# A change to a kernel

A Trainium2 kernel in raw Bass. Each change is traced through the code before it is run; then its result is given, and at the end why.

## The inputs

From the reference program:

~~~python
D_MODEL = 1024
BATCH = 1
SEQ = 256
DEPTH = 2
GRID_W = 64
CTX_LEN = 256
CHUNK = 128
NORM_EPS = 1e-6
ROPE_BASE = 10000.0
NEG_INF = -1e30
RET_HEADS = 4
RET_DK = 128
RET_DV = 256
RET_QK_W = RET_HEADS * RET_DK
RET_V_W = RET_HEADS * RET_DV
SSM_HEADS = 16
SSM_HEAD_DIM = 64
SSM_GROUPS = 2
SSM_STATE = 128
SSM_CONV = 3
SSM_INNER = SSM_HEADS * SSM_HEAD_DIM
SSM_BC_W = SSM_GROUPS * SSM_STATE
SSM_XBC_W = SSM_INNER + 2 * SSM_BC_W
ATT_HEADS = 8
ATT_KV_HEADS = 2
ATT_HEAD_DIM = 128
ATT_WINDOW = 128
ATT_BLOCK = 128
ATT_Q_W = ATT_HEADS * ATT_HEAD_DIM
ATT_KV_W = ATT_KV_HEADS * ATT_HEAD_DIM
N_BRANCH = 3
BRANCH_W = RET_V_W
D_FF = 2816
N_EXPERTS = 8
TOP_K = 2
MOE_BLOCK = 128
N_DENSE = (DEPTH + 1) // 2
N_MOE = DEPTH // 2
IN_SPLITS = (RET_QK_W, RET_QK_W, RET_V_W, RET_V_W, SSM_INNER, SSM_XBC_W, SSM_HEADS, ATT_Q_W, ATT_KV_W, ATT_KV_W, N_BRANCH * D_MODEL)
IN_W = sum(IN_SPLITS)
kernel_name = 'hybrid_ret_ssd_swa_moe_dit'
~~~

The reference program's inputs, by name, type and shape:

~~~text
x: float32 [1, 256, 1024]
c: float32 [1, 1024]
ctx: float32 [1, 256, 1024]
c_ctx: float32 [1024]
ada_w: float32 [2, 1024, 6144]
ada_b: float32 [2, 6144]
mix_norm_pre: float32 [2, 1024]
mix_norm_post: float32 [2, 1024]
ffn_norm_pre: float32 [2, 1024]
ffn_norm_post: float32 [2, 1024]
w_in: float32 [2, 1024, 10256]
ret_decay: float32 [2, 2, 4]
ssm_conv_w: float32 [2, 3, 1536]
ssm_conv_b: float32 [2, 1536]
ssm_dt_bias: float32 [2, 2, 16]
ssm_a_log: float32 [2, 2, 16]
ssm_d: float32 [2, 2, 16]
ssm_norm_w: float32 [2, 1024]
att_sink: float32 [2, 8]
w_branch: float32 [2, 3, 1024, 1024]
w_out: float32 [2, 1024, 1024]
ffn_w1: float32 [1, 1024, 2816]
ffn_w3: float32 [1, 1024, 2816]
ffn_w2: float32 [1, 2816, 1024]
moe_router: float32 [1, 1024, 8]
moe_w1: float32 [1, 8, 1024, 2816]
moe_w3: float32 [1, 8, 1024, 2816]
moe_w2: float32 [1, 8, 2816, 1024]
~~~

## The kernel

This version passes the check below. Parts that the changes do not touch are left out, as marked.

~~~python
from contextlib import ExitStack
import numpy as np
import concourse.bass as bass
from concourse import mybir
F32 = mybir.dt.float32
F32R = mybir.dt.float32r
ACT = mybir.ActivationFunctionType
ALU = mybir.AluOpType
AX = mybir.AxisListType
P = 128
D = 1024
KD = D // P
SEQ, CTX = 256, 256
NT = (SEQ + CTX) // P
TOK = NT * P
X_TILES, ALL_TILES = [2, 3], [0, 1, 2, 3]
DEPTH = 2
EPS = 1e-6
GRID_W = 64
BLK = 512
RH, DK, DV = 4, 128, 256
SH, HD, SG, ST = 16, 64, 2, 128
HG = SH // SG
XBC = SH * HD + 2 * SG * ST
# ... lines 25 to 30 left out
SPLITS = dict(rq=RH * DK, rk=RH * DK, rv=RH * DV, rg=RH * DV, sz=SH * HD, xbc=XBC, dt=SH,
              aq=AH * AD, akv=2 * KVH * AD, gate=3 * D)
COL = {}
_at = 0
for _name, _width in SPLITS.items():
    COL[_name] = _at
    _at += _width
IN_W = _at
CONSTS = dict(ident=P, tri_f=P, tri_b=P, neg_up=P, neg_low=P, ones=P, dist_f=P, dist_b=P, iota=P,
# ... lines 40 to 54 left out
def constants():
# ... lines 56 to 60 left out
    put("ident", np.eye(P, dtype=np.float32))
# ... lines 62 to 80 left out
    for name, ang, scale in (("rq", ret, 1.0), ("rk", ret, DK ** -0.5), ("aq", att, AD ** -0.5), ("ak", att, 1.0)):
        for part, fn in (("cos", np.cos), ("sin", np.sin)):
            t = (fn(ang).astype(np.float32) * np.float32(scale)).reshape(2, P, 64).transpose(1, 0, 2)
# ... lines 84 to 92 left out
def program(nc, t, dump=lambda *a: None):
    ctx = ExitStack()
    with ctx:
# ... lines 96 to 109 left out
        ps = [ctx.enter_context(nc.psum_tensor(f"bank{i}", [P, BLK], F32)) for i in range(8)]
# ... lines 111 to 113 left out
        ident = const("ident")
        cols = [sb(f"param_cols{l}", [P, P]) for l in range(DEPTH)]
        norm_cols = [sb(f"norm_cols{l}", [P, 24]) for l in range(DEPTH)]
# ... lines 117 to 120 left out
        xres = sb("xres", [P, NT, D])
# ... lines 122 to 129 left out
        outT = [sb(f"outT_{n}", [P, KD, TOK], F32R) for n in ("hi", "lo")]
        merged_at = top[0]
        merged = sb("merged", [P, NT, D])
# ... lines 133 to 140 left out
        def unit_block(w, col, width=BLK):
            v = w.rearrange("(k p) n -> p k n", p=P)
            for half in range(2):
                units.append(v[:, 4 * half:4 * half + 4, col:col + width])
        def stage_units(name, add):
            a = len(units)
            add()
            span[name] = (a, len(units))
        for l in range(DEPTH):
            w_in, wb, wo = t["w_in"][l], t["w_branch"][l], t["w_out"][l]
            def cols_of(name, n):
                for b in range(n):
                    unit_block(w_in, COL[name] + b * BLK)
# ... lines 154 to 171 stand in the diff
                def add_ffn():
                    for f in range(FF // 256):
                        for w in (w1, w3):
                            units.append(w.rearrange("(k p) n -> p k n", p=P)[:, :, f * 256:f * 256 + 256])
                stage_units("ffn_up", add_ffn)
                stage_units("ffn_down", lambda: [
# ... lines 178 to 188 left out
        def split_hi(act, g):
            if g >= n_units:
                return
            act.wait_ge(raw_loaded[g % 2], 16 * (g // 2 + 1))
            if g >= 2:
                act.wait_ge(unit_used, g - 1)
            act.activation(view(whi, g), view(raw, g), ACT.Copy).then_inc(hi_ready, 1)
# ... lines 196 to 212 left out
        def project(pe, g, banks, tiles, src=None):
            for u in range(2):
                project_half(pe, g, u, banks, tiles, src)
        def project_half(pe, g, u, banks, tiles, src=None):
            pe.wait_ge(lo_ready, g + u + 1)
            w = [view(whi, g + u), view(wlo, g + u)]
            for k in range(4):
                kk = 4 * u + k
                for j, tile in enumerate(tiles):
                    a = [h[:, kk, tile * P:(tile + 1) * P] for h in (src or hT)]
                    last = three(pe, ps[banks[j]][:, :], a, [w[0][:, k, :], w[1][:, k, :]], kk == 0, kk == KD - 1)
# ... lines 224 to 240 left out
        def ada_unit(l, chunk, u):
            c = chunk * D + u * 256
# ... lines 243 to 247 left out
        def ada_turn(pe, out, rows, u):
            for m in range(2):
                f = 2 * u + m
                last = pe.matmul(out[:, 2 * f:2 * f + 2], rows[:, m * P:(m + 1) * P], ident[0:2, 0:2], start=True, stop=True)
            return last
        def ada_finish(dve, l, chunk, out):
# ... lines 254 to 260 left out
            if chunk in (2, 5):
                j = (chunk - 2) // 3
                dve_step(dve, dve.tensor_tensor(gains[l][:, 2 + j, :, :], m, spread(norm_cols[l][:, 8 * j:8 * j + 8], KD, 2), ALU.mult))
        def param_rows(eng, l, done):
            rows, nrows = row_bufs(l)
            for name, src in (("ada_b", t["ada_b"][l]), ("mix_pre", t["mix_norm_pre"][l]), ("ffn_pre", t["ffn_norm_pre"][l]),
                              ("conv_w", t["ssm_conv_w"][l].rearrange("w n -> (w n)")), ("conv_b", t["ssm_conv_b"][l])):
                eng.dma_start(rows[ROW[name]:ROW[name] + ROWS[name], :], src.rearrange("(a p) -> a p", p=P)).then_inc(done, 16)
# ... lines 269 to 273 left out
        def turn_params(pe, l, turned):
            rows, nrows = row_bufs(l)
            pe.transpose(ps[0][:, 0:N_ROWS], rows[:, :], ident[0:N_ROWS, 0:N_ROWS])
            pe.transpose(ps[0][:, N_ROWS:N_ROWS + 24], nrows[:, :], ident[0:24, 0:24]).then_inc(turned, 1)
        def take_params(dve, l, turned):
            dve.wait_ge(turned, 1)
            dve_step(dve, dve.tensor_copy(cols[l][:, 0:N_ROWS], ps[0][:, 0:N_ROWS]))
            dve_step(dve, dve.tensor_copy(norm_cols[l][:, :], ps[0][:, N_ROWS:N_ROWS + 24]))
        def setup():
# ... lines 283 to 287 left out
                stage_sem(n) for n in ("turned", "cond_turned", "cond_out", "summed", "rows_out", "ada_done"))
            unit_in = [stage_sem(f"ada_unit_in{i}") for i in range(8)]
            with nc.Block() as block:
                @block.sync
                def _(sp):
# ... lines 293 to 295 left out
                    for j, src in enumerate((t["ctx"], t["x"])):
                        sp.dma_start(xres[:, 2 * j:2 * j + 2, :], src[0].rearrange("(t p) d -> p t d", p=P)).then_inc(x_in[j], 16)
                    param_rows(sp, 1, params_in)
                    for l in range(DEPTH):
                        for a, b, src in ((0, 8, t["ret_decay"][l].rearrange("a b -> (a b)")),
# ... lines 301 to 304 left out
                            sp.dma_start(heads[l][:, a:b], src.partition_broadcast(P)).then_inc(params_in, 16)
# ... lines 306 to 308 left out
                def _(act):
# ... lines 310 to 314 left out
                    for i in range(8):
                        act.wait_ge(summed, i + 1)
                        act.activation(row_buf[:, i % 2, :], ps[6 + i % 2][0:2, 0:256], ACT.Copy).then_inc(rows_out, 1)
                @block.tensor
                def _(pe):
                    pe.wait_ge(const_in, 16)
                    pe.wait_ge(cond_in, 32)
                    pe.transpose(ps[4][:, 0:16], cond_rows[:, :], ident[0:16, 0:16]).then_inc(cond_turned, 1)
# ... lines 323 to 341 left out
        def other_params():
            turned = stage_sem("turned")
            with nc.Block() as block:
# ... lines 345 to 349 left out
                def _(act):
                    for g in range(2):
                        split_hi(act, g)
# ... lines 353 to 365 left out
        def norm(l, tiles, which):
            A, B = gains[l][:, which, :, :], mods[l][:, 24 * which:24 * which + 8, :]
            n = len(tiles)
            xn = at("normed", [P, NT, D], F32, work)
            tmp = at("affine", [P, 2, TOK], F32, work + NT * D * 4)
            squares, roots, normed, turned, affine, parts = (
                stage_sem(s) for s in ("squares", "roots", "normed", "turned", "affine", "parts"))
            ssq, rstd = small[:, 0:4], small[:, 4:8]
            with nc.Block() as block:
                @block.scalar
                def _(act):
# ... lines 377 to 382 left out
                    for d in range(KD):
                        act.wait_ge(turned, d + 1)
                        if d >= 2:
                            act.wait_ge(parts, d - 1)
                        segs = [(0, 2 * P, 1), (2 * P, TOK, 0)] if n == NT else [(0, 2 * P, 0)]
                        for s, (a, b, c) in enumerate(segs):
                            ins = act.activation(tmp[:, d % 2, a:b], ps[d][:, a:b], ACT.Identity,
                                                 scale=A[:, d, c:c + 1], bias=B[:, d, c:c + 1])
                        ins.then_inc(affine, 1)
                @block.vector
                def _(dve):
# ... lines 394 to 396 left out
                    dve.tensor_scalar(rstd[:, lo:hi], ssq[:, lo:hi], 1.0 / D, EPS, ALU.mult, ALU.add).then_inc(roots, 1)
# ... lines 398 to 402 left out
                    for d in range(KD):
# ... lines 404 to 406 left out
                        dve.tensor_tensor(hT[1][:, d, lo * P:hi * P], tmp[:, d % 2, 0:w],
                                          hT[0][:, d, lo * P:hi * P].bitcast(F32), ALU.subtract).then_inc(parts, 1)
# ... lines 409 to 416 left out
        def ssm_project(l):
# ... lines 418 to 433 left out
            with nc.Block() as block:
# ... lines 435 to 441 left out
                def _(act):
                    split_hi(act, a1 + 1)
                    for n in range(3):
# ... lines 445 to 452 left out
                        for m in range(4):
                            i = 4 * n + m
                            act.activation(acc[:, m, :], ps[4 * (n % 2) + m][:, :], ACT.Identity,
                                           scale=cw[:, 12 + i:13 + i], bias=cb[:, i:i + 1]).then_inc(acc_set, 1)
# ... lines 457 to 517 left out
                def _(pe):
# ... lines 519 to 531 left out
                    for n in range(3):
# ... lines 533 to 536 left out
                        for u in range(2):
# ... lines 538 to 547 left out
                            if n == 0 and u == 0:
                                pe.wait_ge(dt_copied, 1)
                                for tile in range(NT):
                                    last = pe.transpose(ps[6][:, tile * SH:(tile + 1) * SH], dtT[:, tile * P:(tile + 1) * P],
                                                        ident[0:SH, 0:SH])
# ... lines 553 to 574 left out
        def ssm_tensors():
            bT = at("B_T", [P, SG, TOK], F32, work + 16384)
            cT = at("C_T", [P, SG, TOK], F32, work + 20480)
            btok = at("B_tok", [P, NT, SG * ST], F32, work + 24576)
            xtok = at("x_tok", [P, NT, D], F32, outT_at)
            y = at("y_ssm", [P, NT, D], F32, work)
            return bT, cT, btok, xtok, y
        ORDER = ([0, 1, 2, 3], [1, 0, 3, 2])
        def ssm_mix(l, tiles, ada_chunks):
# ... lines 584 to 593 left out
            state = at("ssm_state", [P, 2, SG, 512], F32, work + 36864)
# ... lines 595 to 609 left out
            jobs = [(tile, g) for tile in tiles for g in range(SG)]
            steps = [(s, d, g) for s in range(NT) for d in range(2) for g in range(SG)]
# ... lines 612 to 618 left out
            def ada_copy(act, i):
# ... lines 620 to 622 left out
                act.activation(ada_row[:, :], ps[6][0:2, 0:256], ACT.Copy).then_inc(ada_out, 1)
            with nc.Block() as block:
# ... lines 625 to 716 left out
                def _(pe):
# ... lines 718 to 766 left out
                            if n_up >= 2:
                                pe.wait_ge(update_out, n_up - 1)
                            pe.matmul(ps[n_up % 2][:, :], btok[:, tile, g * ST:(g + 1) * ST], xw[:, :],
                                      start=True, stop=True).then_inc(update, 1)
                            n_up += 1
                    while todo:
# ... lines 773 to 797 stand in the diff
            gate = at("z_gate", [P, NT, 512], F32, work + 16384)
            junk = at("squares_junk", [P, 512], F32, work + 24576)
            gated, silu_out, squared, roots, scaled, turned, hi_out, parts = (
                stage_sem(s) for s in ("gated", "silu_out", "squared", "roots", "scaled", "turned", "hi_out", "parts"))
            ssq = small[:, 8:16]
            n = len(tiles)
            lo = 2 * tiles[0]
            with nc.Block() as block:
# ... lines 806 to 812 left out
                def _(act):
                    for g in range(SG):
                        for u in range(2):
                            split_hi(act, a0 + 2 * g + u + 2)
                        act.wait_ge(unit_used, a0 + 2 * g + 2)
                        if g:
                            act.wait_ge(gated, n)
                        for j in range(n):
                            act.activation(gate[:, j, :], ps[4 * g + j][:, :], ACT.Silu).then_inc(silu_out, 1)
                        for j, tile in enumerate(tiles):
                            act.wait_ge(gated, n * g + j + 1)
                            act_step(act, act.activation(junk[:, :], y[:, tile, g * 512:(g + 1) * 512], ACT.Square,
                                                         accum_out=ssq[:, 2 * tile + g:2 * tile + g + 1]))
# ... lines 826 to 833 stand in the diff
                        for j, tile in enumerate(tiles):
                            dve.wait_ge(silu_out, n * g + j + 1)
                            yo = y[:, tile, g * 512:(g + 1) * 512]
                            dve.tensor_tensor(yo, yo, gate[:, j, :], ALU.mult).then_inc(gated, 1)
                    dve.wait_ge(squared, 1)
                    dve.tensor_scalar(ssq[:, lo:8], ssq[:, lo:8], 1.0 / 512, EPS, ALU.mult, ALU.add).then_inc(roots, 1)
                    dve.wait_ge(roots, 2)
                    dve_step(dve, dve.reciprocal(ssq[:, lo:8], ssq[:, lo:8]))
                    for g in range(SG):
                        for tile in tiles:
                            yo = y[:, tile, g * 512:(g + 1) * 512]
# ... lines 845 to 856 stand in the diff
            gate = at("merge_gate", [P, 2, NT, 512], F32, work)
# ... lines 858 to 863 stand in the diff
                    loads(sp, f"merge{branch}_{l}")
                @block.gpsimd
                def _(pool):
                    splits_lo(pool, f"merge{branch}_{l}")
# ... lines 868 to 875 stand in the diff
                        for u in range(2, 4):
                            split_hi(act, a0 + 4 * b + u + 2)
                @block.vector
                def _(dve):
                    for b in range(2):
                        dve.wait_ge(unit_used, a0 + 4 * b + 4)
                        for j, tile in enumerate(tiles):
                            dve.wait_ge(gate_out, n * b + j + 1)
                            out = merged[:, tile, b * 512:(b + 1) * 512]
                            if first:
                                dve.tensor_tensor(out, gate[:, b, j, :], ps[4 + j][:, :], ALU.mult).then_inc(merged_out, 1)
                            else:
                                pt = part[:, j % 2, :]
                                dve_step(dve, dve.tensor_tensor(pt, gate[:, b, j, :], ps[4 + j][:, :], ALU.mult))
                                dve.tensor_tensor(out, out, pt, ALU.add).then_inc(merged_out, 1)
                @block.tensor
                def _(pe):
# ... lines 893 to 899 stand in the diff
            end_stage()
        def rope(dve, out, src, tile, table, n_heads, tmp, axial):
            half = 32 if axial else 64
            pairs = n_heads * (2 if axial else 1)
            def parts(a):
                v = a.rearrange("p (h e w) -> p h e w", e=2, w=half)
# ... lines 906 to 914 left out
            s1, s2 = (shaped(v) for v in parts(src))
            o1, o2 = (shaped(v) for v in parts(out))
# ... lines 917 to 924 left out
        def ret_tensors():
# ... lines 926 to 928 left out
            o = at("ret_o", [P, NT, D], F32, work + 24576)
            qtok = at("q_tok", [P, NT, RH * DK], F32, work + 40960)
            v = at("ret_v", [P, NT, D], F32, outT_at)
# ... lines 932 to 938 left out
        def decays_act(act, lg_dve, lg_act, exps_done):
            decay, wts, gam, logs, t1, t2, tmp = ret_decays()
            act.wait_ge(lg_dve, 1)
            act.activation(t2, t1, ACT.Exp, scale=-1.0).then_inc(lg_act, 1)
# ... lines 943 to 945 left out
            for d in range(2):
                for h in range(RH):
                    act.activation(tmp[:, 4 * d + h, :], const("dist_f" if d == 0 else "dist_b"), ACT.Exp,
                                   scale=logs[:, 4 * d + h:4 * d + h + 1])
            for kind in range(4):
                act.activation(wts[:, kind * 8:kind * 8 + 8], logs, ACT.Exp,
                               scale=const("ret_w")[:, kind:kind + 1])
            act.activation(gam, logs, ACT.Exp, scale=float(P)).then_inc(exps_done, 1)
# ... lines 954 to 967 left out
        def ret_project(l, q_tiles):
# ... lines 969 to 975 left out
            banks = [[4 * (n % 2) + j for j in range(len(b))] for n, b in enumerate(blocks)]
            with nc.Block() as block:
# ... lines 978 to 984 left out
                def _(act):
                    decays_act(act, lg_dve, lg_act, exps_done)
                    for n in range(4):
                        for u in range(2):
                            split_hi(act, a0 + 2 * n + u + 2)
                        if n >= 2:
                            act.wait_ge(unit_used, a0 + 2 * n + 2)
                            act.wait_ge(out, done[n - 1])
                            for j, tile in enumerate(blocks[n]):
                                act.activation(v[:, tile, (n - 2) * 512:(n - 1) * 512], ps[banks[n][j]][:, :],
                                               ACT.Copy).then_inc(out, 1)
                    for i in range(2 * RH):
# ... lines 997 to 999 left out
                        act.activation(dst[:, h, lo:TOK], ps[i][:, 0:TOK - lo], ACT.Copy).then_inc(turned_out, 1)
                @block.vector
                def _(dve):
                    decays_dve(dve, l, lg_dve, lg_act, exps_done, decay_done)
                    for n, (dst, table) in enumerate(((qtok, "rq"), (ktok, "rk"))):
                        dve.wait_ge(unit_used, a0 + 2 * n + 2)
                        for j, tile in enumerate(blocks[n]):
                            src = ps[banks[n][j]][:, :]
                            if tile < 2:
                                scale = 1.0 if n == 0 else DK ** -0.5
                                dve.tensor_scalar(dst[:, tile, :], src, scale, None, ALU.mult).then_inc(out, 1)
                            else:
                                rope(dve, dst[:, tile, :], src, tile, table, RH, tmp, False).then_inc(out, 1)
                                dve.wait_ge(out, (done[n - 1] if n else 0) + j + 1)
                @block.tensor
                def _(pe):
                    for n in range(4):
                        if n >= 2:
                            pe.wait_ge(out, done[n - 2])
                        project(pe, a0 + 2 * n, banks[n], blocks[n])
                    pe.wait_ge(out, done[3])
                    for i in range(2 * RH):
                        src, h, tiles = (qtok, i, q_tiles) if i < RH else (ktok, i - RH, ALL_TILES)
                        for j, tile in enumerate(tiles):
                            last = pe.transpose(ps[i][:, j * P:(j + 1) * P], src[:, tile, h * DK:(h + 1) * DK], ident)
                        last.then_inc(turned, 1)
            end_stage()
        def ret_mix(l, tiles):
# ... lines 1028 to 1042 left out
            with nc.Block() as block:
                @block.scalar
                def _(act):
                    for j, tile in enumerate(tiles):
                        for b in range(2):
                            act.wait_ge(intra, 2 * j + b + 1)
                            act.activation(o[:, tile, b * 512:(b + 1) * 512], ps[2 + b][:, :], ACT.Copy).then_inc(intra_out, 1)
# ... lines 1050 to 1131 left out
        def ret_gate(l, tiles):
            a0, b0 = span[f"g{l}"]
            o = ret_tensors()[3]
            gate = at("ret_silu", [P, NT, 512], F32, work)
            junk = at("ret_junk", [P, DV], F32, work + 8192)
            squared, roots, silu_out, gated, turned, hi_out, parts = (
                stage_sem(s) for s in ("squared", "roots", "silu_out", "gated", "turned", "hi_out", "parts"))
            ssq = small[:, 0:16]
            n, lo = len(tiles), 4 * tiles[0]
            with nc.Block() as block:
# ... lines 1142 to 1148 left out
                def _(act):
# ... lines 1150 to 1154 left out
                    act.activation(small[:, 16:17], small[:, lo:lo + 1], ACT.Copy).then_inc(squared, 1)
                    act.wait_ge(roots, 1)
                    act.activation(ssq[:, lo:16], ssq[:, lo:16], ACT.Sqrt).then_inc(roots, 1)
                    for b in range(2):
                        for u in range(2):
                            split_hi(act, a0 + 2 * b + u + 2)
                        act.wait_ge(unit_used, a0 + 2 * b + 2)
                        if b:
# ... lines 1163 to 1170 stand in the diff
                    dve.tensor_scalar(ssq[:, lo:16], ssq[:, lo:16], 1.0 / DV, EPS, ALU.mult, ALU.add).then_inc(roots, 1)
                    dve.wait_ge(roots, 2)
                    dve_step(dve, dve.reciprocal(ssq[:, lo:16], ssq[:, lo:16]))
                    for b in range(2):
                        for j, tile in enumerate(tiles):
                            dve.wait_ge(silu_out, n * b + j + 1)
                            for h in range(2):
                                hh = 2 * b + h
                                oo = o[:, tile, hh * DV:(hh + 1) * DV]
                                ins = dve.scalar_tensor_tensor(oo, oo, ssq[:, 4 * tile + hh:4 * tile + hh + 1],
# ... lines 1181 to 1192 stand in the diff
            kT = at("att_kT", [P, KVH, TOK], F32, work + 16384)
            v = at("att_v", [P, NT, KVH * AD], F32, work + 20480)
            tok = at("att_tok", [P, NT, 512], F32, work + 24576)
            return qT, kT, v, tok
        def att_project(l, q_tiles):
# ... lines 1198 to 1206 left out
            with nc.Block() as block:
# ... lines 1208 to 1214 left out
                def _(act):
                    for n in range(3):
                        for u in range(2):
                            split_hi(act, a0 + 2 * n + u + 2)
                        for i in range(turns[n], turns[n + 1]):
# ... lines 1220 to 1223 left out
                            act.activation(dst[:, lo:TOK], ps[bank0[n] + m][:, 0:TOK - lo], ACT.Copy).then_inc(turned_out, 1)
                @block.vector
                def _(dve):
                    for n in range(3):
# ... lines 1228 to 1231 left out
                        for j, tile in enumerate(blocks[n]):
                            src = ps[bank0[n] + j]
                            if n == 2:
                                dve.tensor_copy(v[:, tile, :], src[:, 256:512])
                            if tile < 2:
                                dve.tensor_scalar(tok[:, tile, 0:w], src[:, 0:w], AD ** -0.5 if n < 2 else 1.0, None,
                                                  ALU.mult).then_inc(out, 1)
                            else:
                                rope(dve, tok[:, tile, 0:w], src[:, 0:w], tile, "aq" if n < 2 else "ak", heads_of[n],
# ... lines 1241 to 1243 left out
                def _(pe):
                    def turn(n):
                        pe.wait_ge(out, done[n])
                        for i in range(turns[n], turns[n + 1]):
                            m = i - turns[n]
                            for j, tile in enumerate(blocks[n]):
                                last = pe.transpose(ps[bank0[n] + m][:, j * P:(j + 1) * P], tok[:, tile, m * AD:(m + 1) * AD], ident)
# ... lines 1251 to 1260 left out
        def att_mix(l, tiles):
# ... lines 1262 to 1264 left out
            scores, maxed, summed, normed, turned, turned_out, summed_v, hi_out, parts = (
                stage_sem(s) for s in ("scores", "maxed", "summed", "normed", "turned", "turned_out", "summed_v", "hi_out", "parts"))
# ... lines 1267 to 1273 left out
            with nc.Block() as block:
                @block.scalar
                def _(act):
                    for n in range(len(jobs) + 1):
# ... lines 1278 to 1284 left out
                        if n:
                            tile, kv = jobs[n - 1]
                            act.wait_ge(summed_v, n)
                            act.activation(outT[0][:, 4 * kv:4 * kv + 4, tile * P:(tile + 1) * P],
                                           ps[6 + (n - 1) % 2][:, :].rearrange("p (h t) -> p h t", h=AG), ACT.Copy).then_inc(hi_out, 1)
                @block.vector
                def _(dve):
# ... lines 1292 to 1317 left out
                    def tail(n):
                        tile, kv = jobs[n]
                        dve.wait_ge(hi_out, n + 1)
                        s = slice(tile * P, (tile + 1) * P)
                        dve.tensor_tensor(outT[1][:, 4 * kv:4 * kv + 4, s], ps[6 + n % 2][:, :].rearrange("p (h t) -> p h t", h=AG),
                                          outT[0][:, 4 * kv:4 * kv + 4, s].bitcast(F32), ALU.subtract).then_inc(parts, 1)
# ... lines 1324 to 1341 left out
                def _(pe):
# ... lines 1343 to 1353 left out
                    for n, (tile, kv) in enumerate(jobs):
# ... lines 1355 to 1358 left out
                        for k in range(nk):
                            if n_turn >= 2:
                                pe.wait_ge(turned_out, n_turn - 1)
                            for h in range(AG):
                                last = pe.transpose(ps[4 + k % 2][:, h * P:(h + 1) * P], pr[:, n % 2, h, k * P:(k + 1) * P], ident)
                            last.then_inc(turned, 1)
                            n_turn += 1
                        if n >= 2:
                            pe.wait_ge(parts, n - 1)
# ... lines 1368 to 1373 left out
        def post_rows_pe(pe, l, which, conds, rows_sum, rows_out, banks):
            for i, c in enumerate(conds):
                for half in range(2):
                    m = 2 * i + half
                    if m >= len(banks):
                        pe.wait_ge(rows_out, m - len(banks) + 1)
                    for d in range(4):
                        w = gains[l][:, 2 + which, 4 * half + d, c:c + 1].to_broadcast([P, P])
                        last = pe.matmul(ps[banks[m % len(banks)]][:, d * P:(d + 1) * P], w, ident, start=True, stop=True)
                    last.then_inc(rows_sum, 1)
        def post_rows_act(act, rows, conds, rows_sum, rows_out, banks):
            for i, c in enumerate(conds):
                for half in range(2):
                    m = 2 * i + half
                    act.wait_ge(rows_sum, m + 1)
                    act.activation(rows[:, c, half * 512:(half + 1) * 512], ps[banks[m % len(banks)]][:, :],
                                   ACT.Copy).then_inc(rows_out, 1)
        def post_norm_act(act, yb, tiles, ssq, junk, y_out, squared, roots):
# ... lines 1392 to 1394 left out
            act.activation(small[:, 126:127], small[:, 125:126], ACT.Copy).then_inc(squared, 1)
# ... lines 1396 to 1398 left out
        def post_norm_dve(dve, yb, rows, tiles, ssq, squared, roots, rows_out, n_rows, x_out):
            lo = tiles[0]
            dve.wait_ge(squared, 1)
            dve.tensor_scalar(ssq[:, lo:NT], ssq[:, lo:NT], 1.0 / D, EPS, ALU.mult, ALU.add).then_inc(roots, 1)
# ... lines 1403 to 1410 left out
        def out_project(l, tiles):
# ... lines 1412 to 1417 left out
            rows_sum, rows_out, turned, hi_out, parts, y_out, squared, roots, x_out = (
                stage_sem(s) for s in ("rows_sum", "rows_out", "turned", "hi_out", "parts", "y_out", "squared", "roots", "x_out"))
            ssq = small[:, 0:4]
            with nc.Block() as block:
# ... lines 1422 to 1446 left out
                def _(pe):
# ... lines 1448 to 1450 left out
                    pe.wait_ge(parts, KD)
# ... lines 1452 to 1457 left out
        def ffn_up():
# ... lines 1459 to 1463 left out
            silu_out, g_done, chain = stage_sem("silu_out"), stage_sem("g_done"), stage_sem("chain")
# ... lines 1465 to 1467 left out
            with nc.Block() as block:
# ... lines 1469 to 1484 left out
                def _(act):
                    act.sem_inc(silu_out, 2)
                    with act.Fori(0, rounds) as i:
                        for u in range(2):
# ... lines 1489 to 1491 left out
                            act.activation(flat(whi, g), flat(raw, g), ACT.Copy).then_inc(hi_ready, 1)
                            if u == 0:
                                for j in range(2):
                                    act.wait_ge(g_done, 2 * i + j + 1)
                                    act.activation(silu[:, j, :], ps[j][:, :], ACT.Silu).then_inc(silu_out, 1)
                @block.vector
                def _(dve):
                    dve.sem_inc(g_done, 2)
                    with dve.Fori(0, rounds) as i:
                        dve.wait_ge(unit_used, 2 * i + a0 + 2)
                        for j in range(2):
                            dve.wait_ge(silu_out, 2 * i + j + 3)
# ... lines 1504 to 1510 left out
                def _(pe):
                    with pe.Fori(0, rounds) as i:
                        for u in range(2):
                            g = a0 + u
                            pe.wait_ge(lo_ready, 2 * i + g + 1)
                            pe.wait_ge(silu_out if u == 0 else g_done, 2 * i + 2)
# ... lines 1517 to 1594 left out
        def load_moe(sp, expert, x, v):
            w, k, a, c, b = plan[v % U]
            slot = (U * x + v) % RAW_RING
            src = w[:, bass.ds(expert, 1), k:k + a, c:c + b].rearrange("p e k n -> p (e k) n")
            sp.dma_start(unit_part(moe_raw, slot, v), src).then_inc(raw_m[slot], 16)
        def moe_route(l):
# ... lines 1601 to 1616 left out
            with nc.Block() as block:
# ... lines 1618 to 1624 left out
                def _(act):
# ... lines 1626 to 1629 left out
                    for m in range(4):
                        act.wait_ge(rows_sum, m + 1)
                        act.activation(rows[:, m // 2, (m % 2) * 512:(m % 2 + 1) * 512], ps[m][:, :], ACT.Copy).then_inc(rows_out, 1)
                    for f in range(KD):
                        act.wait_ge(turned, f + 1)
                        act.activation(hT[0][:, f, 2 * P:TOK], ps[f][:, 0:2 * P], ACT.Copy).then_inc(hi_out, 1)
# ... lines 1636 to 1640 left out
                def _(dve):
# ... lines 1642 to 1645 left out
                    dve.tensor_scalar(ssq, ssq, 1.0 / D, EPS, ALU.mult, ALU.add).then_inc(roots, 1)
# ... lines 1647 to 1656 left out
                    for f in range(KD):
                        dve.wait_ge(hi_out, f + 1)
                        dve.tensor_tensor(hT[1][:, f, 2 * P:TOK], ps[f][:, 0:2 * P], hT[0][:, f, 2 * P:TOK].bitcast(F32),
                                          ALU.subtract).then_inc(parts, 1)
# ... lines 1661 to 1671 left out
                        dve_step(dve, dve.tensor_tensor(cmp[:, j, 1, :], cmp[:, j, 1, :], const("before"), ALU.mult))
# ... lines 1673 to 1693 left out
                def _(pe):
# ... lines 1695 to 1705 left out
                    pe.wait_ge(parts, KD)
# ... lines 1707 to 1720 left out
        def moe_experts():
# ... lines 1722 to 1750 left out
            def hi(act, i, x, v):
                act.wait_ge(raw_m[raw_slot(x, v)], 16 * (2 * U // RAW_RING) * i + 16 * ((U * x + v) // RAW_RING + 1))
                act.activation(moe_hi[:, v % RING, :], moe_raw[:, raw_slot(x, v), :], ACT.Copy).then_inc(hi_m, 1)
# ... lines 1754 to 1772 left out
            def gather(pe, nn):
                pe.wait_ge(pick_ready, 3 * nn + 3)
                for i in range(4):
                    src, half = htok[i // 2], i % 2
# ... lines 1777 to 1800 left out
            with nc.Block() as block:
# ... lines 1802 to 1826 left out
                def _(act):
# ... lines 1828 to 1830 left out
                    act.sem_inc(silu_out, 2)
# ... lines 1832 to 1835 left out
                    with act.Fori(0, passes * (NE // 2)) as i:
                        for x in range(2):
                            n = 2 * i + x
                            for u in range(U):
                                act.wait_ge(used, U * n + u + 1)
                                hi(act, i, x, u + AHEAD)
                                if u == 3:
                                    act.wait_ge(put_sum, n + 1)
                                    act.activation(put[:, :], ps[4][:, 0:2 * P], ACT.Copy).then_inc(put_out, 1)
                                for b in range(NB):
                                    if u == h1_end[b] + 1:
                                        w = plan[h1_end[b]][4]
                                        act.wait_ge(g_done, NB * n + b + 1)
                                        act.activation(silu[:, b % 2, 0:w], ps[b % 2][:, 0:w], ACT.Silu).then_inc(silu_out, 1)
                                    if u == turn_after[b] + 1:
                                        k = 4 if b < NB - 1 else 2
                                        act.wait_ge(turned, NB * n + b + 1)
                                        act.activation(gT[0][:, 4 * b:4 * b + k, :],
                                                       ps[4 + b % 2][:, 0:k * P].rearrange("p (k s) -> p k s", k=k),
                                                       ACT.Copy).then_inc(hi_out, 1)
# ... lines 1856 to 1860 left out
                            act.activation(ytmp[:, 512:D], ps[7][:, :], ACT.Copy, scale=w_slot[:, 0:1]).then_inc(ye_out, 1)
                @block.vector
                def _(dve):
# ... lines 1864 to 1875 left out
                    with dve.Fori(0, passes * (NE // 2)) as i:
                        for x in range(2):
                            n = 2 * i + x
                            step = LoopSteps(dve_loop, 1, n)
                            for u in range(U):
# ... lines 1881 to 1887 left out
                                for b in range(NB):
                                    if u == h3_end[b] + 1:
                                        w = plan[h3_end[b]][4]
                                        dve.wait_ge(silu_out, NB * n + b + 3)
# ... lines 1892 to 1894 left out
                                    if u == turn_after[b] + 2:
                                        k = 4 if b < NB - 1 else 2
                                        dve.wait_ge(hi_out, NB * n + b + 1)
# ... lines 1898 to 1911 left out
                def _(pe):
# ... lines 1913 to 1915 left out
                    with pe.Fori(0, passes * (NE // 2)) as i:
                        for x in range(2):
# ... lines 1918 to 1920 left out
                            for u in range(U):
# ... lines 1922 to 1925 left out
                                if u < up:
                                    b = min(u // 4, NB - 1)
                                    is_h3 = plan[u][0] is w3
                                    if u in (4 * b, 4 * b + 2) or b == NB - 1:
                                        pe.wait_ge(g_done if is_h3 else silu_out, NB * n + b + 1)
# ... lines 1931 to 2052 left out
~~~

## The check

Each version is built for the chip and then run in the instruction-level simulator with its race detector on. The run must end, and the outputs must be finite and agree with the reference within bounds. A version can fail by a data race, a semaphore race, a deadlock, NaN or inf, wrong values, a read of memory that it has not written, or a refusal by the build. The simulator fills memory that was never written with NaN and refuses most reads of bytes that still belong to an earlier tile. The race detector takes semaphore waits and drains, with what follows from them, as order. Queue order serves between TensorE's matmuls and transposes, except in the row-tile case below; on another engine it does not order a compute instruction's write after an earlier compute instruction's read, whatever the distance. It also counts as data races, when nothing orders them, two engines on one PSUM bank and 32-partition quadrant, reads included; two matmuls from different row tiles of one tiling mode into one bank and quadrant; and two Pool instructions in which different Q7 cores both read or both write the same 16 partitions, the cores being counted from each operand's start partition. A wait on an engine's compute instruction covers its earlier compute instructions. Most reads of SBUF or PSUM bytes last written under another tensor's name are refused, padding included.

## Change 1, to the kernel above

~~~diff
--- before.py
+++ after.py
@@ -154,18 +154,21 @@
             def add_ssm():
                 units.append(w_in.rearrange("(k p) n -> p k n", p=P)[:, :, COL["dt"]:COL["dt"] + SH])
                 cols_of("xbc", 3)
-            def add_merge(n):
+            def add_gate(n, b):
+                unit_block(w_in, COL["gate"] + n * D + b * BLK)
+            def add_merge(n, early):
                 for b in range(2):
-                    unit_block(w_in, COL["gate"] + n * D + b * BLK)
+                    if b or not early:
+                        add_gate(n, b)
                     unit_block(wb[n], b * BLK)
             stage_units(f"ssm{l}", add_ssm)
-            stage_units(f"z{l}", lambda: cols_of("sz", 2))
-            stage_units(f"merge1_{l}", lambda: add_merge(1))
+            stage_units(f"z{l}", lambda: [cols_of("sz", 2), add_gate(1, 0)])
+            stage_units(f"merge1_{l}", lambda: add_merge(1, True))
             stage_units(f"ret{l}", lambda: [cols_of("rq", 1), cols_of("rk", 1), cols_of("rv", 2)])
-            stage_units(f"g{l}", lambda: cols_of("rg", 2))
-            stage_units(f"merge0_{l}", lambda: add_merge(0))
+            stage_units(f"g{l}", lambda: [cols_of("rg", 2), add_gate(0, 0)])
+            stage_units(f"merge0_{l}", lambda: add_merge(0, True))
             stage_units(f"att{l}", lambda: [cols_of("aq", 2), cols_of("akv", 1)])
-            stage_units(f"merge2_{l}", lambda: add_merge(2))
+            stage_units(f"merge2_{l}", lambda: add_merge(2, False))
             stage_units(f"out{l}", lambda: [unit_block(wo, b * BLK) for b in range(2)])
             if l == 0:
                 w1, w3, w2 = t["ffn_w1"][0], t["ffn_w3"][0], t["ffn_w2"][0]
@@ -773,25 +776,27 @@
                         modulation()
                     turn_row(len(ada_units) - 1)
             end_stage()
-        def turn_to_outT(pe, src, tiles, f_range, ready, turned, parts):
+        def turn_to_outT(pe, src, tiles, f_range, ready, turned, parts, banks=range(8)):
+            nb = len(banks)
             for f in f_range:
                 if ready is not None:
                     pe.wait_ge(*ready(f))
-                if f >= 8:
-                    pe.wait_ge(parts, f - 7)
+                if f >= nb:
+                    pe.wait_ge(parts, f - nb + 1)
                 for j, tile in enumerate(tiles):
-                    last = pe.transpose(ps[f % 8][:, j * P:(j + 1) * P], src[:, tile, f * P:(f + 1) * P], ident)
+                    last = pe.transpose(ps[banks[f % nb]][:, j * P:(j + 1) * P], src[:, tile, f * P:(f + 1) * P], ident)
                 last.then_inc(turned, 1)
-        def outT_hi(act, tiles, f, turned, hi_out, scale=1.0):
+        def outT_hi(act, tiles, f, turned, hi_out, scale=1.0, banks=range(8)):
             lo, n = tiles[0] * P, len(tiles) * P
             act.wait_ge(turned, f + 1)
-            act.activation(outT[0][:, f, lo:lo + n], ps[f % 8][:, 0:n], ACT.Identity if not isinstance(scale, float) else ACT.Copy,
+            act.activation(outT[0][:, f, lo:lo + n], ps[banks[f % len(banks)]][:, 0:n], ACT.Identity if not isinstance(scale, float) else ACT.Copy,
                            scale=scale).then_inc(hi_out, 1)
-        def outT_lo(dve, tiles, f, hi_out, parts, scale=1.0):
+        def outT_lo(dve, tiles, f, hi_out, parts, scale=1.0, banks=range(8)):
             lo, n = tiles[0] * P, len(tiles) * P
             dve.wait_ge(hi_out, f + 1)
-            dve.scalar_tensor_tensor(outT[1][:, f, lo:lo + n], ps[f % 8][:, 0:n], scale,
+            dve.scalar_tensor_tensor(outT[1][:, f, lo:lo + n], ps[banks[f % len(banks)]][:, 0:n], scale,
                                      outT[0][:, f, lo:lo + n].bitcast(F32), ALU.mult, ALU.subtract).then_inc(parts, 1)
+        LATE_BANKS = [4, 5, 6, 7]
         def ssm_gate(l, tiles):
             a0, b0 = span[f"z{l}"]
             y = ssm_tensors()[4]
@@ -826,8 +831,10 @@
                     act.activation(small[:, 16:17], small[:, 0:1], ACT.Copy).then_inc(squared, 1)
                     act.wait_ge(roots, 1)
                     act.activation(ssq[:, lo:8], ssq[:, lo:8], ACT.Sqrt).then_inc(roots, 1)
+                    for u in range(2):
+                        split_hi(act, a0 + 2 * SG + u + 2)
                     for f in range(KD):
-                        outT_hi(act, tiles, f, turned, hi_out, norm_cols[l][:, 16 + f:17 + f])
+                        outT_hi(act, tiles, f, turned, hi_out, norm_cols[l][:, 16 + f:17 + f], LATE_BANKS)
                 @block.vector
                 def _(dve):
                     for g in range(SG):
@@ -845,12 +852,15 @@
                             ins = dve.tensor_scalar(yo, yo, ssq[:, 2 * tile + g:2 * tile + g + 1], None, ALU.mult)
                         ins.then_inc(scaled, 1)
                     for f in range(KD):
-                        outT_lo(dve, tiles, f, hi_out, parts, norm_cols[l][:, 16 + f:17 + f])
+                        outT_lo(dve, tiles, f, hi_out, parts, norm_cols[l][:, 16 + f:17 + f], LATE_BANKS)
                 @block.tensor
                 def _(pe):
                     for g in range(SG):
                         project(pe, a0 + 2 * g, [4 * g + j for j in range(n)], tiles)
-                    turn_to_outT(pe, y, tiles, range(KD), lambda f: (scaled, f // 4 + 1), turned, parts)
+                    pe.wait_ge(silu_out, n)
+                    project(pe, a0 + 2 * SG, range(n), tiles)
+                    pe.wait_ge(silu_out, 2 * n)
+                    turn_to_outT(pe, y, tiles, range(KD), lambda f: (scaled, f // 4 + 1), turned, parts, LATE_BANKS)
             end_stage()
         def merge(l, branch, tiles, first):
             a0, b0 = span[f"merge{branch}_{l}"]
@@ -858,6 +868,8 @@
             part = at("merge_part", [P, 2, 512], F32, work + 16384)
             gate_out, merged_out = stage_sem("gate_out"), stage_sem("merged_out")
             n = len(tiles)
+            early = branch != 2
+            a0 -= 2 * early
             with nc.Block() as block:
                 @block.sync
                 def _(sp):
@@ -868,8 +880,9 @@
                 @block.scalar
                 def _(act):
                     for b in range(2):
-                        for u in range(2):
-                            split_hi(act, a0 + 4 * b + u + 2)
+                        if b or not early:
+                            for u in range(2):
+                                split_hi(act, a0 + 4 * b + u + 2)
                         act.wait_ge(unit_used, a0 + 4 * b + 2)
                         for j in range(n):
                             act.activation(gate[:, b, j, :], ps[j][:, :], ACT.Sigmoid).then_inc(gate_out, 1)
@@ -893,7 +906,8 @@
                     for b in range(2):
                         if b:
                             pe.wait_ge(gate_out, n)
-                        project(pe, a0 + 4 * b, range(n), tiles)
+                        if b or not early:
+                            project(pe, a0 + 4 * b, range(n), tiles)
                         if b:
                             pe.wait_ge(merged_out, n)
                         project(pe, a0 + 4 * b + 2, [4 + j for j in range(n)], tiles, outT)
@@ -1163,8 +1177,10 @@
                             act.wait_ge(gated, n)
                         for j in range(n):
                             act.activation(gate[:, j, :], ps[4 * b + j][:, :], ACT.Silu).then_inc(silu_out, 1)
+                    for u in range(2):
+                        split_hi(act, a0 + 4 + u + 2)
                     for f in range(KD):
-                        outT_hi(act, tiles, f, turned, hi_out)
+                        outT_hi(act, tiles, f, turned, hi_out, banks=LATE_BANKS)
                 @block.vector
                 def _(dve):
                     dve.wait_ge(squared, 1)
@@ -1181,12 +1197,15 @@
                                                                gate[:, j, h * DV:(h + 1) * DV], ALU.mult, ALU.mult)
                             ins.then_inc(gated, 1)
                     for f in range(KD):
-                        outT_lo(dve, tiles, f, hi_out, parts)
+                        outT_lo(dve, tiles, f, hi_out, parts, banks=LATE_BANKS)
                 @block.tensor
                 def _(pe):
                     for b in range(2):
                         project(pe, a0 + 2 * b, [4 * b + j for j in range(n)], tiles)
-                    turn_to_outT(pe, o, tiles, range(KD), lambda f: (gated, n * (f // 4 + 1)), turned, parts)
+                    pe.wait_ge(silu_out, n)
+                    project(pe, a0 + 4, range(n), tiles)
+                    pe.wait_ge(silu_out, 2 * n)
+                    turn_to_outT(pe, o, tiles, range(KD), lambda f: (gated, n * (f // 4 + 1)), turned, parts, LATE_BANKS)
             end_stage()
         def att_tensors():
             qT = at("att_qT", [P, AH, TOK], F32, work)
~~~

### Trace

1. Inventory, hunk by hunk.
 - Unit list: `add_gate` is new. The first gate block (2 units) of branches 1 and 0 moves from `merge1_`/`merge0_` to the end of `z`/`g`. `merge2_` passes `early=False`.
 - `turn_to_outT`, `outT_hi`, `outT_lo`: a `banks` parameter replaces `f % 8`; `LATE_BANKS = [4, 5, 6, 7]`.
 - `ssm_gate`: ACT gains two `split_hi`; PE gains a wait on `silu_out` n, `project(pe, a0 + 2 * SG, range(n), tiles)` into banks 0..n-1, and a wait on 2n; transposes move to banks 4..7.
 - `merge`: `a0 -= 2 * early`; for b = 0 the gate splits and the gate project are skipped when early.
 - `ret_gate`: the same additions as `ssm_gate`.

2. Unit numbering. `stage_units` takes `len(units)` before and after `add()`, and each `unit_block` appends two units. `z` becomes sz0 (Z, Z+1), sz1 (Z+2, Z+3), gate b0 (Z+4, Z+5), so its span is Z..Z+6. `merge1_` then holds wb b0 (M, M+1), gate b1 (M+2, M+3), wb b1 (M+4, M+5), with M = Z+6. In `merge`, a0 = M-2 = Z+4. The projections are a0+2 = M (wb b0), a0+4 = M+2 (gate b1) and a0+6 = M+4 (wb b1), each meeting the right weights. For `merge2_`, both blocks add gate then wb, and `a0 -= 2 * False` changes nothing. The lambdas run inside `stage_units` at once, so a late-bound `l` or `w_in` cannot mislead. `ret`, `att` and `out` take positions from span.

3. Is every unit split exactly once by ACT? The scheme is that a stage [a, b) splits a+2..b+1, and `other_params` splits 0 and 1. In `ssm_gate`, g=0 gives Z+2, Z+3; g=1 gives Z+4, Z+5; the new lines give Z+6, Z+7, which are b and b+1. In `merge`, b=0 skips its first pair, then u=2,3 gives a0+4, a0+5 = M+2, M+3. At b=1 come a0+6, a0+7 = M+4, M+5, then a0+8, a0+9 = M+6, M+7. The next stage starts at M+6, so its first two are ready. `ret_gate`: G+2..G+5, then G+6, G+7. No gap or repeat. The bodies of `loads` and `splits_lo` are left out; they are called with the stage name, as in the `merge` call. Whether they run the same two ahead is not printed, but ACT's range keeps its relation to the span.

4. Can the weight ring lock in `ssm_gate`? Split Z+4 waits `unit_used` Z+3, and Z+5 waits Z+4; PE's first two projections give both. PE then waits `silu_out` n, which ACT posts in g=0 before reaching the g=1 splits. PE's third project needs `lo_ready` Z+5 and Z+6, fed by hi splits of Z+4 and Z+5 in ACT's g=1 trip. ACT's new split Z+6 waits `unit_used` Z+5, meaning unit Z+4 consumed. PE reaches that without any later ACT work: its last ACT wait was n. Split Z+7 waits Z+6, posted after unit Z+5. ACT sits before `outT_hi` meanwhile, and PE does not need `hi_out` for the third project. No cycle closes.

5. Does the root chain cross it? ACT waits `roots` 1, which DVE posts after `squared`; that needs Silu and Square, complete before the new splits. DVE's `scaled` needs only the second root. PE waits 2n, then `scaled`, and both are upstream of the new splits. The chain remains acyclic.

6. PSUM for the early gate. Banks 0..n-1 held sz0 and are read by ACT as `ps[4 * g + j]` with g = 0, each posting `silu_out`. PE waits n before overwriting: for n = 4, value 4 covers banks 0..3; for n = 2, value 2 covers banks 0 and 1. Meanwhile ACT may read 4..4+n-1 for g = 1, which are different banks. DVE reads SBUF `gate`, not PSUM, in this phase. The project uses `kk == 0` as start and `kk == KD - 1` as end, and no other group enters its banks.

7. Transposes into 4..7. f = 0 uses bank 4, whose reader was Silu of g = 1; `silu_out` 2n closes that. f = 3 uses bank 7 without a parts wait. f = 4 returns to bank 4 and waits `parts` 4-4+1 = 1, posted by `outT_lo` for f = 0, itself after `hi_out` 1, so both readers are finished. f = 5 waits 2; f = 7 waits 4 and uses bank 7, last read at f = 3. ACT and DVE index `banks[f % 4]` identically. Could ACT's read of bank 4 meet DVE's? DVE waits `hi_out` f+1, and ACT's next read of that bank waits `turned` f+5, which follows `parts`. Ordered.

8. Does the pending gate survive to `merge`? Nothing printed in either gate stage writes banks 0..3 after it: all transposes name `LATE_BANKS`. The call sequence is left out; unit order, which the running counter must follow, puts `merge1_` directly after `z` and `merge0_` directly after `g`. The bodies of `end_stage` are not printed. Would `tiles` differ between gate and merge? Those call arguments are unprinted too, but the old code already needed outT for the same tiles.

9. `merge` first trip, early. ACT waits `unit_used` a0+2 = M, already reached by the last gate matmul, so it orders the Sigmoid reads of banks 0..n-1 after their writes. PE simultaneously projects M, M+1 into 4..4+n-1: disjoint banks. ACT then posts `gate_out` 1..n and splits M+2, waiting `unit_used` M+1, which PE supplies from unit M. DVE waits a0+4 = M+2, that is, both wb units, then reads bank 4+j. At b = 1 PE waits `gate_out` n before writing banks 0..n-1, and `merged_out` n before 4.. again. ACT's wait a0+6 = M+4 follows the gate project, and DVE's a0+8 = M+6 is the final count. All reachable.

10. Operands of the early project: hT is the default source, and the same stage reads it for sz or rg, so it is live. Weights whi/wlo: the hi slot of Z+6 overwrites that of Z+4 only after `unit_used` Z+5, and PE's use came after `lo_ready`, covering Pool's read of it.

11. `ret_gate`. PE: G..G+3, wait n, project G+4 into 0..n-1, wait 2n, transposes gated by `gated` n or 2n. ACT's b=1 splits G+4 and G+5, waits `gated` n, posts Silu, then splits G+6 after `unit_used` G+5. `gated` n depends on DVE with `roots` alone. The first-trip Silu read banks 0..3, so wait n closes the overwrite. `outT_hi` keyword `banks=` leaves scale 1.0 and the Copy path. outT overlays `ret_v`, finished before this stage as before.

12. Weighing. No printed line yields a conflict, missing count or wrong unit. The riskiest new access is the gate project over banks 0..n-1 inside `ssm_gate`, closed by `pe.wait_ge(silu_out, n)`, with its result held until Sigmoid by the move to `LATE_BANKS`. What remains uncertain is the unprinted `loads`, `splits_lo` and call order. The forecast is that the version passes.

Verdict before the run: it passes the check (chance of passing: 92 in 100).

### Result

The version passed the check.

## Why change 1 passed

A near version failed with a data race:

~~~text
PsumBankConflict: PSUM bank conflict (core 0): PE WRITE(bank4) and the earlier Activation READ(bank4) both use PSUM bank 4, partitions 0-31, and nothing orders them: the earlier instruction is Activation instruction #239 and engine PE is only synchronized with Activation instructions through #238.
Prior Instruction I-4198 : ACT Activation wait:S[gated_9]>=4 out=[dt.float32@ret_silu_4111_set:[[2048, 128], [1, 512]]] in=[dt.float32@bank4_set:[[512, 128], [1, 512]], 0, 1, 0] func=ActivationFunctionType.Silu  update:S[silu_out_9]++1
[cut]
~~~

From that version to this one:

~~~diff
--- before.py
+++ after.py
@@ -860,4 +860,5 @@
                     pe.wait_ge(silu_out, n)
                     project(pe, a0 + 2 * SG, range(n), tiles)
+                    pe.wait_ge(silu_out, 2 * n)
                     turn_to_outT(pe, y, tiles, range(KD), lambda f: (scaled, f // 4 + 1), turned, parts, LATE_BANKS)
             end_stage()
@@ -1204,4 +1205,5 @@
                     pe.wait_ge(silu_out, n)
                     project(pe, a0 + 4, range(n), tiles)
+                    pe.wait_ge(silu_out, 2 * n)
                     turn_to_outT(pe, o, tiles, range(KD), lambda f: (gated, n * (f // 4 + 1)), turned, parts, LATE_BANKS)
             end_stage()
~~~

The easiest place to break is `ret_gate`, where the transposes into `LATE_BANKS` start at bank 4 with f = 0. Their ready wait is `lambda f: (gated, n * (f // 4 + 1))`, so f = 0 waits only for `gated` n. That covers the Silu reads of b = 0, not those of b = 1 from `ps[4 * b + j]`, banks 4 to 7. `pe.wait_ge(silu_out, 2 * n)` covers them.

The near version lacks that line. Its message names a PE write of bank4 against the Silu that waits `gated_9` >= 4 (n = 4, b = 1) and writes `ret_silu`. PE was synchronized only through Activation #238, one short of #239.

Before the change, f = 0 to 3 used banks 0 to 3. Bank 4 came at f = 4, behind `gated` 2n, which follows every Silu.

In `ssm_gate` the added wait is redundant: `scaled` follows `roots` and `squared`, which ACT posts after all Silus. The near message names no pair there.

The deciding rule comes from the check and the message: two engines on one bank and quadrant need an order, reads included. The PSUM page of the Trainium skill reports such overlap as `PSUM_COLLISION` on trn2. No chip run is shown.

The trace in hindsight. The forecast was right. Step 7 names the wait, with "`silu_out` 2n closes that" for bank 4 and the Silu of g = 1; step 11 repeats the wait for `ret_gate`, where it decides, but does not say that `gated` n alone would miss the b = 1 Silus.

Step 5, "both are upstream of the new splits": `scaled` is not. DVE posts it after the reciprocal and no split waits for it; the chain is still acyclic.

Step 11, "depends on DVE with `roots` alone": DVE also waits `silu_out` n * b + j + 1, met for b = 0 by ACT's earlier Silus.

Steps 3, 8 and 10 rested on left-out bodies of `loads`, `splits_lo`, `end_stage`, `view` and the call order. The pass settles these for this build in the simulator.

To carry over. When transposes are moved to other PSUM banks, check that each existing ready wait still covers the last reader of the new bank. A wait that was enough for bank 0 can be one phase too early for bank 4.
